# Reordering of the shared-KV and query low-rank stage across the engines, with an earlier split of the sample value weights

A Trainium2 kernel in raw Bass, reviewed for correctness before it was run.

## The reference

~~~python
import jax, jax.numpy as jnp
from jax import lax
import numpy as np
D_MODEL = 1024
BATCH = 1
SEQ = 512
DEPTH = 2
DEC_BATCH = 8
DEC_SEQ = 4
PAST_LEN = 4096
PAGE_SIZE = 128
N_A_LAYERS = DEPTH // 2
N_B_LAYERS = DEPTH - N_A_LAYERS
CONV_WIDTH = 31
D_FF = 4 * D_MODEL
N_HEADS = 8
QK_NOPE_DIM = 128
QK_ROPE_DIM = 64
V_HEAD_DIM = 128
Q_LORA = 768
KV_LORA = 256
ROPE_BASE = 10000.0
Q_BLOCK = 128
RMS_EPS = 1e-6
LN_EPS = 1e-5
ATTN_SCALE = (QK_NOPE_DIM + QK_ROPE_DIM) ** -0.5
kernel_name = 'yoco_conformer_conv_mla_decoder_step'
def rmsnorm(x, g):
    xf = x.astype(jnp.float32)
    y = xf * lax.rsqrt(jnp.mean(xf * xf, axis=-1, keepdims=True) + RMS_EPS)
    return (y * g.astype(jnp.float32)).astype(x.dtype)
def layernorm(x, g, b):
    xf = x.astype(jnp.float32)
    mu = jnp.mean(xf, axis=-1, keepdims=True)
    xc = xf - mu
    var = jnp.mean(xc * xc, axis=-1, keepdims=True)
    return (xc * lax.rsqrt(var + LN_EPS) * g.astype(jnp.float32) + b.astype(jnp.float32)).astype(x.dtype)
def rope_tables(pos):
    inv = 1.0 / (ROPE_BASE ** (jnp.arange(0, QK_ROPE_DIM, 2, dtype=jnp.float32) / QK_ROPE_DIM))
    ang = pos.astype(jnp.float32)[:, None] * inv[None, :]
    return jnp.cos(ang), jnp.sin(ang)
def apply_rope(x, cos, sin):
    xf = x.astype(jnp.float32)
    half = QK_ROPE_DIM // 2
    x1, x2 = xf[..., :half], xf[..., half:]
    return jnp.concatenate([x1 * cos - x2 * sin, x2 * cos + x1 * sin], axis=-1).astype(x.dtype)
def conv_module(h, hist, w_pw1, b_pw1, w_dw, b_dw, g_ln, b_ln, w_pw2, b_pw2):
    a = h @ w_pw1 + b_pw1
    u = a[..., :D_MODEL] * jax.nn.sigmoid(a[..., D_MODEL:])
    ext = jnp.concatenate([hist.astype(u.dtype), u], axis=1)
    v = lax.conv_general_dilated(ext, w_dw[:, None, :], (1,), 'VALID',
                                 dimension_numbers=('NWC', 'WIO', 'NWC'),
                                 feature_group_count=D_MODEL) + b_dw
    v = layernorm(v, g_ln, b_ln)
    y = jax.nn.silu(v) @ w_pw2 + b_pw2
    return y, ext[:, -(CONV_WIDTH - 1):]
def squared_relu_mlp(h, w_up, w_down):
    return jnp.square(jax.nn.relu(h @ w_up)) @ w_down
def shared_kv(x, cos, sin, g_kv_in, w_dkv, g_ckv, w_kr):
    hn = rmsnorm(x, g_kv_in)
    ckv = rmsnorm(hn @ w_dkv, g_ckv)
    kpe = apply_rope(hn @ w_kr, cos, sin)
    return ckv, kpe
def mla_queries(h, cos, sin, w_dq, g_q, w_uq, w_qr, w_uk):
    n, t, _ = h.shape
    cq = rmsnorm(h @ w_dq, g_q)
    q_nope = (cq @ w_uq).reshape(n, t, N_HEADS, QK_NOPE_DIM)
    q_pe = apply_rope((cq @ w_qr).reshape(n, t, N_HEADS, QK_ROPE_DIM), cos[:, None, :], sin[:, None, :])
    q_lat = jnp.einsum('nthd,lhd->nthl', q_nope, w_uk)
    return q_lat, q_pe
def prompt_attention(q_lat, q_pe, ckv, kpe):
    n, s, h, l = q_lat.shape
    nb = s // Q_BLOCK
    ql = q_lat.reshape(n, nb, Q_BLOCK, h, l).transpose(1, 0, 2, 3, 4)
    qp = q_pe.reshape(n, nb, Q_BLOCK, h, QK_ROPE_DIM).transpose(1, 0, 2, 3, 4)
    k_pos = jnp.arange(s)
    def block(args):
        qlb, qpb, start = args
        sc = (jnp.einsum('nqhl,nkl->nhqk', qlb, ckv) + jnp.einsum('nqhr,nkr->nhqk', qpb, kpe)).astype(jnp.float32) * ATTN_SCALE
        q_pos = start + jnp.arange(Q_BLOCK)
        mask = k_pos[None, :] <= q_pos[:, None]
        p = jax.nn.softmax(jnp.where(mask, sc, -jnp.inf), axis=-1).astype(ckv.dtype)
        return jnp.einsum('nhqk,nkl->nqhl', p, ckv)
    out = lax.map(block, (ql, qp, jnp.arange(nb) * Q_BLOCK))
    return out.transpose(1, 0, 2, 3, 4).reshape(n, s, h, l)
def sample_attention(q_lat, q_pe, ckv_new, kpe_new, cache_ckv, cache_kpe, page_table):
    t = q_lat.shape[1]
    causal = jnp.arange(t)[None, :] <= jnp.arange(t)[:, None]
    def one(args):
        ql, qp, cn, kn, pages = args
        cp = cache_ckv[pages].reshape(-1, KV_LORA)
        kp = cache_kpe[pages].reshape(-1, QK_ROPE_DIM)
        n_past = cp.shape[0]
        s_past = (jnp.einsum('thl,pl->htp', ql, cp) + jnp.einsum('thr,pr->htp', qp, kp)).astype(jnp.float32) * ATTN_SCALE
        s_new = (jnp.einsum('thl,sl->hts', ql, cn) + jnp.einsum('thr,sr->hts', qp, kn)).astype(jnp.float32) * ATTN_SCALE
        s_new = jnp.where(causal, s_new, -jnp.inf)
        p = jax.nn.softmax(jnp.concatenate([s_past, s_new], axis=-1), axis=-1).astype(cp.dtype)
        return jnp.einsum('htp,pl->thl', p[..., :n_past], cp) + jnp.einsum('hts,sl->thl', p[..., n_past:], cn)
    return lax.map(one, (q_lat, q_pe, ckv_new, kpe_new, page_table))
def setup_inputs(seed: int = 0) -> dict:
    key = jax.random.key(seed)
    ks = iter(jax.random.split(key, 40))
    f32 = jnp.float32
    n_pages = PAST_LEN // PAGE_SIZE
    n_used = DEC_BATCH * n_pages
    n_phys = (n_used * 5) // 4
    def nrm(shape, scale):
        return jax.random.normal(next(ks), shape, f32) * scale
    def gain(shape):
        return 1.0 + nrm(shape, 0.05)
    na, nbl = N_A_LAYERS, N_B_LAYERS
    d = D_MODEL
    page_table = jax.random.permutation(next(ks), n_phys)[:n_used].reshape(DEC_BATCH, n_pages).astype(jnp.int32)
    return {
        'x_prompt': nrm((BATCH, SEQ, d), 1.0),
        'x_sample': nrm((DEC_BATCH, DEC_SEQ, d), 1.0),
        'state_conv': nrm((na, DEC_BATCH, CONV_WIDTH - 1, d), 0.5),
        'cache_ckv': nrm((n_phys, PAGE_SIZE, KV_LORA), 1.0),
        'cache_kpe': nrm((n_phys, PAGE_SIZE, QK_ROPE_DIM), 1.0),
        'page_table': page_table,
        'g_mix': gain((DEPTH, d)),
        'g_ffn': gain((DEPTH, d)),
        'w_up': nrm((DEPTH, d, D_FF), d ** -0.5),
        'w_down': nrm((DEPTH, D_FF, d), 0.5 * D_FF ** -0.5),
        'w_pw1': nrm((na, d, 2 * d), d ** -0.5),
        'b_pw1': nrm((na, 2 * d), 0.02),
        'w_dw': nrm((na, CONV_WIDTH, d), CONV_WIDTH ** -0.5),
        'b_dw': nrm((na, d), 0.02),
        'g_cln': gain((na, d)),
        'b_cln': nrm((na, d), 0.02),
        'w_pw2': nrm((na, d, d), d ** -0.5),
        'b_pw2': nrm((na, d), 0.02),
        'g_kv_in': gain((d,)),
        'w_dkv': nrm((d, KV_LORA), d ** -0.5),
        'g_ckv': gain((KV_LORA,)),
        'w_kr': nrm((d, QK_ROPE_DIM), d ** -0.5),
        'w_uk': nrm((KV_LORA, N_HEADS, QK_NOPE_DIM), KV_LORA ** -0.5),
        'w_uv': nrm((KV_LORA, N_HEADS, V_HEAD_DIM), KV_LORA ** -0.5),
        'w_dq': nrm((nbl, d, Q_LORA), d ** -0.5),
        'g_q': gain((nbl, Q_LORA)),
        'w_uq': nrm((nbl, Q_LORA, N_HEADS * QK_NOPE_DIM), Q_LORA ** -0.5),
        'w_qr': nrm((nbl, Q_LORA, N_HEADS * QK_ROPE_DIM), Q_LORA ** -0.5),
        'w_o': nrm((nbl, N_HEADS * V_HEAD_DIM, d), (N_HEADS * V_HEAD_DIM) ** -0.5),
        'g_final': gain((d,)),
    }
def reference(x_prompt, x_sample, state_conv, cache_ckv, cache_kpe, page_table,
              g_mix, g_ffn, w_up, w_down,
              w_pw1, b_pw1, w_dw, b_dw, g_cln, b_cln, w_pw2, b_pw2,
              g_kv_in, w_dkv, g_ckv, w_kr, w_uk, w_uv,
              w_dq, g_q, w_uq, w_qr, w_o, g_final):
    def run(x, hist, cos, sin, attend):
        n, t, _ = x.shape
        new_hist = []
        ckv = None
        kpe = None
        for l in range(DEPTH):
            h = rmsnorm(x, g_mix[l])
            if l < N_A_LAYERS:
                y, nh = conv_module(h, hist[l], w_pw1[l], b_pw1[l], w_dw[l], b_dw[l],
                                    g_cln[l], b_cln[l], w_pw2[l], b_pw2[l])
                new_hist.append(nh)
            else:
                j = l - N_A_LAYERS
                q_lat, q_pe = mla_queries(h, cos, sin, w_dq[j], g_q[j], w_uq[j], w_qr[j], w_uk)
                o_lat = attend(q_lat, q_pe, ckv, kpe)
                o = jnp.einsum('nthl,lhv->nthv', o_lat, w_uv).reshape(n, t, N_HEADS * V_HEAD_DIM)
                y = o @ w_o[j]
            x = x + y
            x = x + squared_relu_mlp(rmsnorm(x, g_ffn[l]), w_up[l], w_down[l])
            if l == N_A_LAYERS - 1:
                ckv, kpe = shared_kv(x, cos, sin, g_kv_in, w_dkv, g_ckv, w_kr)
        return rmsnorm(x, g_final), jnp.stack(new_hist, axis=0), ckv, kpe
    s = x_prompt.shape[1]
    cos_p, sin_p = rope_tables(jnp.arange(s))
    hist_p = jnp.zeros((N_A_LAYERS, x_prompt.shape[0], CONV_WIDTH - 1, D_MODEL), x_prompt.dtype)
    y_prompt, conv_p, ckv_p, kpe_p = run(x_prompt, hist_p, cos_p, sin_p, prompt_attention)
    past_len = page_table.shape[1] * cache_ckv.shape[1]
    cos_s, sin_s = rope_tables(past_len + jnp.arange(x_sample.shape[1]))
    def attend_sample(q_lat, q_pe, ckv_new, kpe_new):
        return sample_attention(q_lat, q_pe, ckv_new, kpe_new, cache_ckv, cache_kpe, page_table)
    y_sample, conv_s, ckv_s, kpe_s = run(x_sample, state_conv, cos_s, sin_s, attend_sample)
    return (y_prompt, y_sample, conv_p, ckv_p, kpe_p, conv_s, ckv_s, kpe_s)
_drawn_inputs = setup_inputs
def setup_inputs(seed=0):
    import zlib
    import numpy as np
    out = dict(_drawn_inputs(seed))
    spreads = {}
    factors = {'cache_ckv': 2.77,
     'cache_kpe': 5.254,
     'b_pw1': 2.716,
     'b_cln': 4.382,
     'b_pw2': 2.711,
     'g_q': 8.0}
    for name, (base, spread) in spreads.items():
        noise = np.random.default_rng([zlib.crc32(name.encode()), seed]).standard_normal(out[name].shape)
        drawn = base * np.exp(spread * noise) if base else spread * noise
        out[name] = __import__('jax').numpy.asarray(drawn.astype(out[name].dtype))
    for name, factor in factors.items():
        out[name] = (out[name] * factor).astype(out[name].dtype)
    return out
~~~

## The kernel before

This version passed the check below.

Parts that the change does not touch are left out, as marked.

~~~python
from contextlib import ExitStack
import concourse.bass as bass
import numpy as np
from concourse import mybir
F32 = mybir.dt.float32
F32R = mybir.dt.float32r
I32 = mybir.dt.int32
ALU = mybir.AluOpType
ACT = mybir.ActivationFunctionType
AX = mybir.AxisListType
P = 128
D = 1024
DC = D // P
NP = 512
NB, NT = 8, 4
NS = NB * NT
T = NP + NS
HALF = T // 2
FF = 4096
FB = FF // D
TAPS = 31
HIST = TAPS - 1
TP = [8] * (DC - 2) + [12, 15]
NH = 8
ROPE = 64
QL, KL = 768, 256
QC, KC = QL // P, KL // P
PAST, PAGE = 4096, 128
PAGES = PAST // PAGE
RPC = 8
CK = P * RPC
CPS = PAST // CK
NCH = NB * CPS
CB = 4
KG = 9
SCALE = float((P + ROPE) ** -0.5)
BIG = 3.0e38
RMS_EPS, LN_EPS = 1e-6, 1e-5
ROPE_BASE = 10000.0
# ... lines 40 to 45 left out
NVEC = at
# ... lines 47 to 50 left out
NCON = at
# ... lines 52 to 119 left out
def decoder_program(nc, xT, hist, vecs, cons, rope_tab, rows0, page_table, cache_ckv, cache_kpe, w_pw1, w_pw2, w_up, w_down,
# ... lines 121 to 123 left out
    NU = len(units)
# ... lines 125 to 128 left out
    U_UVS, U_WO = at_u["uvs", 0, 0], at_u["wo", 0, 0]
    ML = [U_PW2 + DC, U_WO + DC]
    MB = [units[m].block for m in ML]
    PER = 2 * DC
    LASTF = [m + (FB - 1) * PER for m in ML]
    with ExitStack() as ctx:
        def sb(name, shape, dt=F32, to=ctx):
            return to.enter_context(nc.sbuf_tensor(name, shape, dt))
        def sem(name):
            return ctx.enter_context(nc.semaphore(name))
# ... lines 139 to 154 left out
        ps = ctx.enter_context(nc.psum_tensor("ps", [P, 8, 512], F32))
# ... lines 156 to 257 left out
        RING = (0, 1, 2, 7)
        SUMS = ps[:, 6:8, 0:HALF]
        CONV = ps[:, 4, :]
        POFF = [0, P, 3 * P, 6 * P]
        TOFF = [0, 4 * P, 7 * P, 9 * P]
        TW = [4 * P, 3 * P, 2 * P, P]
        PSN = 2 * P
# ... lines 265 to 278 left out
        NORMS = [DC, DC, DC, DC, KC, QC, DC, DC]
        PROJ = [at_u["uq", h, 0] for h in range(NH)]
        ABS = [[at_u["uk", h, c] for c in range(KC)] for h in range(NH)]
        block = ctx.enter_context(nc.Block())
        @block.sync
        def _(sp):
# ... lines 285 to 287 left out
            def load(n, split=None, f=None):
                b, name, i = blocks[n], blocks[n]["name"], blocks[n]["n"]
                if split is not None:
                    sp.wait_ge(w_lo, split)
                if name == "pw1":
                    parts = [(j * P, w_pw1[:, j * D + i * P:j * D + (i + 1) * P]) for j in range(2)]
# ... lines 294 to 304 left out
                for col, w in parts:
                    sp.dma_start(place_of(n)[:, :, col:col + w.shape[1]],
                                 w.rearrange("(c p) m -> p c m", p=P)).then_inc(w_in[n % 2], 16)
            def split(n):
                return blocks[n - 2]["last"] + 1 if n >= 2 else None
            sp.dma_start(vec[:, :], vecs).then_inc(s_vec, 16)
            load(0)
            for i in range(4):
                sp.dma_start(x[:, 2 * i:2 * i + 2, :], xT[:, 2 * i:2 * i + 2, :]).then_inc(s_x[i], 16)
            sp.dma_start(con[:, :], cons).then_inc(s_con, 16)
            load(1)
            sp.dma_start(exs[:, :, :, 0:HIST].rearrange("p c b t -> p (c b) t"),
                         hist.rearrange("p c b t -> p (c b) t")).then_inc(s_hist, 16)
            sp.dma_start(pt[:, :], page_table).then_inc(s_idx, 16)
            sp.dma_start(r0[:, :], rows0).then_inc(s_idx, 16)
            sp.dma_start(wuv[:, :, :, :], w_uv.rearrange("(c p) h v -> p c h v", p=P)).then_inc(s_att, 16)
            for n in range(2, MB[0]):
                load(n, split(n))
            sp.wait_ge(u_out, 2 * DC)
            sp.dma_start(o_convp, ext[:, :, NP:NP + HIST]).then_inc(s_out, 16)
            sp.dma_start(o_convs.rearrange("p c b t -> p (c b) t"),
                         exs[:, :, :, NT:NT + HIST].rearrange("p c b t -> p (c b) t")).then_inc(s_out, 16)
            def mlp(layer):
                with sp.Fori(0, FB - 1) as f:
                    for j in range(DC):
                        load(MB[layer] + j, f * PER + (ML[layer] + 2 * j - 2), f)
                for j in range(DC):
                    n = MB[layer] + (FB - 1) * DC + j
                    load(n, split(n), FB - 1)
            mlp(0)
            sp.wait_ge(s_out, 32)
            sp.dma_start(wuk[:, :, :], w_ukT).then_inc(s_att, 16)
            sp.dma_start(rope[:, :, :], rope_tab).then_inc(s_att, 16)
            for n in range(MB[0] + FB * DC, units[U_WO].block):
                if blocks[n]["name"] == "uq" and blocks[n]["n"] == 0:
                    sp.wait_ge(lo, 5 * DC + FB * DC + 3)
                    sp.dma_start(o_ckv, kv[:, 0:KC, :]).then_inc(s_out, 16)
                    sp.dma_start(o_kpe, kv[0:ROPE, KC, :]).then_inc(s_out, 16)
                load(n, split(n))
            sp.wait_ge(vs_lo, 2 * (NCH - CB + 1))
            sp.wait_ge(kt_mm, 5 * (NCH - CB + 1))
            for n in range(units[U_WO].block, MB[1]):
                load(n, split(n))
            mlp(1)
            for c in range(DC):
                sp.wait_ge(y_out, c + 1)
                sp.dma_start(o_y[:, c, :], yo[:, c, :]).then_inc(s_out, 16)
            sp.wait_ge(s_out, 64 + 16 * DC)
        @block.gpsimd
        def _(pool):
            pf = nc.gpsimd
            def low(u, written=None):
                pool.wait_ge(w_hi, u + 1 if written is None else written)
                pf.tensor_tensor(weight(wl, u), weight_raw(u), f32(weight(wh, u)), ALU.subtract).then_inc(w_lo, 1)
            def mlp(layer):
                with pool.Fori(0, FB - 1) as i:
                    for j in range(PER):
                        low(ML[layer] + j, i * PER + (ML[layer] + j + 1))
                for j in range(PER):
                    low(LASTF[layer] + j)
            low(0)
            low(1)
            low(2)
            pool.wait_ge(s_idx, 32)
            for k in range(CPS):
# ... lines 370 to 374 left out
            for c in range(DC):
                if c > 0:
                    low(2 * c + 2)
                low(2 * c + 3)
                pool.wait_ge(u_out, 2 * c + 2)
                w = vec[:, VEC["w_dw"] + c * TAPS:VEC["w_dw"] + (c + 1) * TAPS].unsqueeze(1).to_broadcast([P, NB, TAPS])
# ... lines 381 to 406 left out
            for u in range(LASTF[0] + PER, U_UVS):
                low(u)
                if u == PROJ[NH - 1]:
                    pool.wait_ge(pool_at, CPS + NB)
                    pool.wait_ge(w_lo, u + 1)
                    gather(0)
            pool.wait_ge(freed, U_UVS)
            for j in range(1, CB):
                gather(j)
# ... lines 416 to 427 left out
        def _(act):
# ... lines 429 to 432 left out
            def load_roots():
                af.activation(eps[:, 2:3], eps[:, 0:1], ACT.Sqrt).then_inc(act_at, 1)
                own()
            def high(u, landed=None, over=None):
                un = units[u]
                if un.block is None:
# ... lines 439 to 443 left out
                af.activation(weight(wh, u), weight_raw(u), ACT.Copy).then_inc(w_hi, 1)
            def ahead(u):
                if u + 2 < NU and u + 2 not in (U_UVS, U_UVS + 1):
                    high(u + 2)
            def split_hi(dst, a, scale=1.0):
                af.activation(dst, a, ACT.Copy, scale=scale).then_inc(hi, 1)
            nsq = [0]
            def square(a):
                lo_sq()
                af.activation(sq[:, nsq[0] % 2, :], a, ACT.Square).then_inc(sq_out, 1)
# ... lines 454 to 458 left out
            def rotate():
                for k in range(4):
                    af.activation(t1[32 * k:32 * k + 32, :], t0[32 * (k ^ 1):32 * (k ^ 1) + 32, :], ACT.Copy).then_inc(rot, 1)
            act.wait_ge(setup, 2)
            load_roots()
# ... lines 464 to 470 left out
            for c in range(DC):
                square(x[:, c, :])
            ahead(0)
            root_of(D)
            act.wait_ge(s_con, 16)
            for c in range(DC):
                if c > 0:
                    ahead(2 * c)
                if c >= 2:
                    act.wait_ge(conv_mm, c - 1)
                for k in range(TP[c]):
                    af.activation(diag[:, c % 2, k, :], ident, ACT.Copy, scale=V("w_dw", c * TAPS + k)).then_inc(diag_out, 1)
                ahead(2 * c + 1)
                gate_()
                af.activation(t1[:, :], t1[:, :], ACT.Sigmoid, bias=V("b_pw1", DC + c)).then_inc(gate, 1)
            load_roots()
            for c in range(DC):
                sq_in()
                square(v[:, c, :])
            root_of(D, 1)
            y_ = Seq(act, y_in)
            for c in range(DC):
                y_()
                t = (t0, t1)[c % 2][:, :]
                af.activation(t, t, ACT.Silu, bias=V("b_cln", c), scale=V("g_cln", c)).then_inc(act_at, 1)
                own()
                split_hi(mh[:, c, :], t)
            def new_x(u, dst, g):
                ahead(u)
                c = units[u].n
                act.wait_ge(freed, u + 1)
                split_hi(dst[:, c, :], x[:, c, :], V(g, c))
                square(x[:, c, :])
            for c in range(DC):
                new_x(U_PW2 + c, xh, "g_ffn0")
            root_of(D)
            def mlp(layer):
                with act.Fori(0, FB - 1) as i:
                    src_.enter(i, DC)
                    for j in range(PER):
                        u2 = ML[layer] + j + 2
                        high(u2, i * (DC // 2 * 16) + blocks[units[u2].block]["landed"], i * PER + (u2 - 1))
                        if j < DC:
                            src_()
                            split_hi(mh[:, j, :], t1[:, :])
                src_.leave(FB - 1)
                for j in range(DC):
                    ahead(LASTF[layer] + j)
                    src_()
                    split_hi(mh[:, j, :], t1[:, :])
            mlp(0)
            for c in range(DC):
                new_x(LASTF[0] + DC + c, xh, "g_kv")
            root_of(D)
            act.wait_ge(mm, U_KV)
            for c in range(DC):
                split_hi(mh[:, c, :], x[:, c, :], V("g_mix1", c))
            for c in range(KC):
                ahead(U_KV + c)
                act.wait_ge(freed, U_KV + c + 1)
                square(kv[:, c, :])
            ahead(U_KR)
            act.wait_ge(freed, U_KR + 1)
            rotate()
            root_of(KL, 0, rk[:, :])
            for c in (2, 0, 1):
                src_()
                split_hi(kh[:, c, :], kv[:, c, :])
            vt_ = Seq(act, vt_mm)
            for g in range(2):
                vt_()
                af.activation(vh[:, 2 * g:2 * g + 2, :].rearrange("p a b -> p (a b)"), ps[:, 4 + g, :], ACT.Copy).then_inc(vt_hi, 1)
            vt_()
            af.activation(v_new[:, 0, :], ps[0:NS, 6, 0:KL], ACT.Copy).then_inc(vt_hi, 1)
            act.wait_ge(lo, 5 * DC + FB * DC + 3)
            af.activation(k_new[:, :, 0, :], f32(kh[:, :, NP:T]), ACT.Copy).then_inc(kcopy, 1)
            af.activation(k_new[:, :, 1, :], f32(kl[:, :, NP:T]), ACT.Copy).then_inc(kcopy, 1)
            for c in range(QC):
                ahead(U_DQ + c)
                act.wait_ge(freed, U_DQ + c + 1)
                square(t0[:, :])
                split_hi(xh[:, c, :], t0[:, :], V("g_q", c))
            root_of(QL)
            LO_AT = 5 * DC + FB * DC + 3 + QC
            def project(h):
                ahead(PROJ[h])
                act.wait_ge(freed, PROJ[h] + 1)
                split_hi(xh[:, QC + 1, :], t0[:, :])
                if h % 2 == 0:
                    ahead(PROJ[h] + 1)
            def rotary(h):
                if h % 2 == 0:
                    src_()
                    split_hi(xh[:, QC, :], t0[:, :])
            def rotary_samples(h):
                if h % 2 == 0:
                    act.wait_ge(lo, LO_AT + h + h // 2 + 2)
                    for e in range(2):
                        for part, a in enumerate((xh, xl)):
                            for half in range(2):
                                af.activation(
                                    qs[64 * half:64 * half + 64, 2, :, part, NT * (h + e):NT * (h + e + 1)],
                                    f32(a[64 * e:64 * e + 64, QC, NP:T]).rearrange("p (b t) -> p b t", t=NT),
                                    ACT.Copy).then_inc(kcopy, 1)
            def absorb(h):
                for c, u in enumerate(ABS[h]):
                    ahead(u)
                    act.wait_ge(mm, u + 1)
                    bank = 2 * (u % 2)
# ... lines 580 to 582 left out
                if h % 2 == 0:
                    act.wait_ge(freed, at_u["qr", h // 2, 0] + 1)
                    rotate()
            max_, pt_, pv_ = Seq(act, sc_max), Seq(act, pt_mm), Seq(act, pv_mm)
# ... lines 587 to 597 left out
            for h in range(NH):
# ... lines 599 to 617 left out
                act.wait_ge(mm, u + 1)
                af.activation(mh[:, h, 0:NP], ps[:, 2 * (u % 2), :], ACT.Copy).then_inc(uv_hi, 1)
                if h + 1 < NH:
                    softmax(2)
                    softmax(3)
                    rotary_samples(h + 1)
            act.wait_ge(freed, U_UVS)
            kt_, ks_, kn_, kp_, ko_ = (Seq(act, s) for s in (kt_mm, ks_mm, kn_mm, kp_mm, ko_mm))
            slo_, olo_, kmax = Seq(act, ks_sum, 2), Seq(act, ko_sum, 1), Seq(act, ks_max)
            ring = [0]
            def keys(j, groups):
                if j >= NCH:
                    return
                for g in groups:
                    n = 5 * j + g
                    if n >= KG:
                        act.wait_ge(ks_mm, 2 * ((n - KG) // 5) + (2 if (n - KG) % 5 > 1 else 1))
                    kt_()
                    af.activation(kslot(0, n), ps[:, RING[ring[0] % 4], :], ACT.Copy).then_inc(kt_hi, 1)
# ... lines 637 to 648 left out
            keys(0, range(5))
            for j in range(NCH + 4):
                keys(j + 1, (0, 1))
                if 1 <= j <= NCH:
                    i = j - 1
                    w = CK + NS * (i % CPS == CPS - 1)
# ... lines 655 to 660 left out
                if j > CPS and j % CPS == 2:
                    act.wait_ge(e_wn, j // CPS)
                    af.activation(wn[NS:2 * NS, :], wn[0:NS, :], ACT.Copy).then_inc(e_dup, 1)
                if 2 <= j <= NCH + 1:
                    ko_()
                    olo_()
                    af.activation(olo[:, :], ps[0:2 * NS, 6, 0:KL], ACT.Copy).then_inc(ko_lo, 1)
                if j < NCH:
                    scores_low(0)
                keys(j + 1, (2,))
                if 1 <= j <= NCH:
                    kp_()
                    if j >= 2:
                        act.wait_ge(ko_mm, j - 1)
                    af.activation(pts[:, 0:RPC, 0, :], ps[:, 5, 0:RPC * NS].rearrange("p (r q) -> p r q", q=NS),
                                  ACT.Copy).then_inc(kp_hi, 1)
                    if j % CPS == 0:
                        af.activation(pts[0:NS, RPC, 0, :], ps[0:NS, 5, PSN:PSN + NS], ACT.Copy).then_inc(kp_hi, 1)
                if j < NCH:
                    scores_low(1)
                    if j % CPS == CPS - 1:
                        kn_()
                        af.activation(slon[:, :], ps[NS:2 * NS, RING[ring[0] % 4], 0:NS], ACT.Copy).then_inc(kn_lo, 1)
                        ring[0] += 1
                if j > CPS and j % CPS == 3:
                    act.wait_ge(e_mm, j // CPS)
                    b = j // CPS - 1
                    af.activation(osh[:, :, :, NT * b:NT * b + NT].rearrange("p c h t -> p (c h) t"),
                                  ps[:, RING[ring[0] % 4], 0:KC * NS].rearrange("p (a t) -> p a t", t=NT), ACT.Copy).then_inc(e_hi, 1)
                    ring[0] += 1
                keys(j + 1, (3,))
                keys(j + 1, (4,))
                if j < NCH:
                    values_high(j, 0)
                    values_high(j, 1)
            high(U_UVS)
            high(U_UVS + 1)
            for n in range(NH // 4):
                u = U_UVS + n
                act.wait_ge(mm, u + 1)
                af.activation(mh[:, 4 * n:4 * n + 4, NP:T], ps[:, 2 * (u % 2), 0:4 * NS].rearrange("p (h s) -> p h s", s=NS), ACT.Copy).then_inc(uv_hi, 1)
            for n in range(NH // 4):
                ahead(U_UVS + n)
            for c in range(DC):
                new_x(U_WO + c, xh2, "g_ffn1")
            root_of(D)
            mlp(1)
            for c in range(DC):
                u = LASTF[1] + DC + c
                ahead(u)
                act.wait_ge(freed, u + 1)
                square(x[:, c, :])
            root_of(D)
        @block.vector
        def _(dve):
            df = nc.vector
            hi_, sq_, root_, own = Seq(dve, hi), Seq(dve, sq_out), Seq(dve, root), Seq(dve, dve_at)
            nsq = [0]
            def link(ins):
                ins.then_inc(dve_at, 1)
                own()
            nlo = [0]
            def low(dst, a, high, scale=None):
                nlo[0] += 1
                hi_()
                if scale is None:
                    df.tensor_tensor(dst, a, f32(high), ALU.subtract).then_inc(lo, 1)
                else:
                    df.scalar_tensor_tensor(dst, a, scale, f32(high), ALU.mult, ALU.subtract).then_inc(lo, 1)
            def low_done():
                dve.wait_ge(lo, nlo[0])
            def add_square(begin):
                sq_()
                a = sq[:, nsq[0] % 2, :]
# ... lines 735 to 740 left out
            def reciprocal(to=None):
                root_()
                r = to or rstd[:, :]
                link(df.reciprocal(r, r))
            def scaled(u, dst):
                dve.wait_ge(mm, u + 1)
                df.tensor_tensor(halves(dst), acc_of(u), halves(rstd[:, :]), ALU.mult).then_inc(freed, 1)
                dve.wait_ge(freed, u + 1)
            df.memset(eps[:, 0:1], RMS_EPS).then_inc(setup, 1)
            df.memset(eps[:, 1:2], LN_EPS).then_inc(setup, 1)
            link(df.memset(ext[:, :, 0:HIST], 0.0))
            dve.wait_ge(s_vec, 16)
            for c in range(DC):
                low(xl[:, c, :], x[:, c, :], xh[:, c, :], V("g_mix0", c))
            for c in range(DC):
                add_square(c == 0)
# ... lines 757 to 765 left out
            def gated(c):
                dve.wait_ge(gate, c + 1)
                df.scalar_tensor_tensor(ext[:, c, HIST:], t0[:, 0:NP], V("b_pw1", c), t1[:, 0:NP], ALU.add, ALU.mult).then_inc(u_out, 1)
                df.scalar_tensor_tensor(exs[:, c, :, HIST:], t0[:, NP:T].rearrange("p (b t) -> p b t", t=NT), V("b_pw1", c),
                                        t1[:, NP:T].rearrange("p (b t) -> p b t", t=NT), ALU.add, ALU.mult).then_inc(u_out, 1)
# ... lines 771 to 800 left out
            dve.wait_ge(mean_mm, 1)
            link(df.tensor_scalar(halves(t0[:, :]), SUMS, 1.0 / D, None, ALU.mult))
            for c in range(DC):
                df.tensor_tensor(v[:, c, :], v[:, c, :], t0[:, :], ALU.subtract).then_inc(sq_src, 1)
            nsq[0] += DC
            sq_(DC)
            reciprocal()
            def normed_v(c):
                df.tensor_tensor((t0, t1)[c % 2][:, :], v[:, c, :], rstd[:, :], ALU.mult).then_inc(y_in, 1)
            normed_v(0)
            for c in range(DC):
                if c + 1 < DC:
                    low_done()
                    normed_v(c + 1)
                low(ml[:, c, :], (t0, t1)[c % 2][:, :], mh[:, c, :])
            def new_x(u, dst, high, g, bias=None):
                c = units[u].n
                dve.wait_ge(mm, u + 1)
                if bias is None:
                    df.tensor_tensor(halves(x[:, c, :]), acc_of(u), halves(x[:, c, :]), ALU.add).then_inc(freed, 1)
                else:
                    df.scalar_tensor_tensor(halves(x[:, c, :]), acc_of(u), V(bias, c), halves(x[:, c, :]), ALU.add, ALU.add).then_inc(freed, 1)
                dve.wait_ge(freed, u + 1)
                low(dst[:, c, :], x[:, c, :], high[:, c, :], V(g, c))
                add_square(c == 0)
            for c in range(DC):
                new_x(U_PW2 + c, xl, xh, "g_ffn0", "b_pw2")
            reciprocal()
            def up(u, j, over=None):
                over = u + 1 if over is None else over
                dve.wait_ge(mm, over)
                df.tensor_tensor(halves(t0[:, :]), acc_of(u), halves(rstd[:, :]), ALU.mult).then_inc(freed, 1)
                dve.wait_ge(freed, over)
                df.scalar_tensor_tensor(t1[:, :], t0[:, :], 0.0, t0[:, :], ALU.max, ALU.mult).then_inc(src, 1)
                low(ml[:, j, :], t1[:, :], mh[:, j, :])
            def down(u, c, over=None):
                dve.wait_ge(mm, u + 1 if over is None else over)
                df.tensor_tensor(halves(x[:, c, :]), acc_of(u), halves(x[:, c, :]), ALU.add).then_inc(freed, 1)
            def mlp(layer):
                with dve.Fori(0, FB - 1) as i:
                    hi_.enter(i, DC)
                    for j in range(DC):
                        up(ML[layer] + j, j, i * PER + (ML[layer] + j + 1))
                    for j in range(DC):
                        down(ML[layer] + DC + j, j, i * PER + (ML[layer] + DC + j + 1))
                hi_.leave(FB - 1)
                nlo[0] += (FB - 2) * DC
                for j in range(DC):
                    up(LASTF[layer] + j, j)
            mlp(0)
            for c in range(DC):
                new_x(LASTF[0] + DC + c, xl, xh, "g_kv")
            reciprocal()
            for c in range(DC):
                low(ml[:, c, :], x[:, c, :], mh[:, c, :], V("g_mix1", c))
            for c in range(KC):
                scaled(U_KV + c, kv[:, c, :])
                add_square(c == 0)
            nrot = [0]
            def turn(dst):
                nrot[0] += 4
                dve.wait_ge(s_att, 48)
                dve.wait_ge(rot, nrot[0])
                df.tensor_tensor(t1[:, :], t1[:, :], sin, ALU.mult).then_inc(dve_at, 1)
                df.tensor_tensor(t0[:, :], t0[:, :], cos, ALU.mult).then_inc(dve_at, 1)
                own(2)
                df.tensor_tensor(dst, t0[:, :], t1[:, :], ALU.add).then_inc(src, 1)
            scaled(U_KR, t0[:, :])
            turn(kv[:, 2, :])
            reciprocal(rk[:, :])
            for c in range(KC):
                df.scalar_tensor_tensor(kv[:, c, :], kv[:, c, :], V("g_ckv", c), rk[:, :], ALU.mult, ALU.mult).then_inc(src, 1)
            for c in (2, 0, 1):
                low(kl[:, c, :], kv[:, c, :], kh[:, c, :])
            for g in range(2):
                dve.wait_ge(vt_hi, g + 1)
                a = vh[:, 2 * g:2 * g + 2, :].rearrange("p a b -> p (a b)")
                df.tensor_tensor(vl[:, 2 * g:2 * g + 2, :].rearrange("p a b -> p (a b)"), ps[:, 4 + g, :], f32(a), ALU.subtract).then_inc(vt_lo, 1)
            dve.wait_ge(vt_hi, 3)
            df.tensor_tensor(v_new[:, 1, :], ps[0:NS, 6, 0:KL], f32(v_new[:, 0, :]), ALU.subtract).then_inc(vt_lo, 1)
            for c in range(QC):
                scaled(U_DQ + c, t0[:, :])
                low(xl[:, c, :], t0[:, :], xh[:, c, :], V("g_q", c))
                add_square(c == 0)
            reciprocal()
            def project(h):
                scaled(PROJ[h], t0[:, :])
                low(xl[:, QC + 1, :], t0[:, :], xh[:, QC + 1, :])
                low_done()
            def rotary(h):
                if h % 2 == 0:
                    turn(t0[:, :])
                    low(xl[:, QC, :], t0[:, :], xh[:, QC, :])
                    low_done()
            qhi_ = Seq(dve, q_hi)
            def absorb(h):
                if h % 2 == 0:
                    scaled(at_u["qr", h // 2, 0], t0[:, :])
                for c, u in enumerate(ABS[h]):
                    bank = 2 * (u % 2)
                    qhi_(2)
                    df.tensor_tensor(ql[:, c, :], ps[:, bank, :], f32(qh[:, c, :]), ALU.subtract)
                    df.tensor_tensor(qs[:, c, :, 1, NT * h:NT * h + NT], ps[:, bank + 1, 0:NS].rearrange("p (b t) -> p b t", t=NT),
                                     f32(qs[:, c, :, 0, NT * h:NT * h + NT]), ALU.subtract).then_inc(freed, 1)
            sc_, exp_, pth_, pvh_ = Seq(dve, sc_mm), Seq(dve, pr_exp), Seq(dve, pt_hi), Seq(dve, pv_hi)
            def prob(i):
# ... lines 907 to 921 left out
            nuv = [0]
            def uv(u, dst, high, n):
                nuv[0] += 1
                dve.wait_ge(uv_hi, nuv[0])
                a = ps[:, 2 * (u % 2), 0:n]
                if units[u].kind == "uvs":
                    a = a.rearrange("p (h s) -> p h s", s=NS)
                df.tensor_tensor(dst, a, f32(high), ALU.subtract).then_inc(freed, 1)
            project(0)
            absorb(0)
# ... lines 932 to 934 left out
            for h in range(NH):
# ... lines 936 to 951 left out
                if h + 1 < NH:
                    softmax((2, 3))
            dve.wait_ge(freed, U_UVS)
            kth_, ksl_, knl_, ksx_, kph_, kol_ = (Seq(dve, s) for s in (kt_hi, ks_lo, kn_lo, ks_exp, kp_hi, ko_lo))
            ring = [0]
# ... lines 957 to 1037 left out
            for c in range(DC):
                u = LASTF[1] + DC + c
                dve.wait_ge(mm, u + 1)
                df.tensor_tensor(halves(x[:, c, :]), acc_of(u), halves(x[:, c, :]), ALU.add).then_inc(freed, 1)
                add_square(c == 0)
            reciprocal()
# ... lines 1044 to 1046 left out
        def _(pe):
# ... lines 1048 to 1050 left out
            def begin(u, split=None, free=None):
                pe.wait_ge(w_lo, u + 1 if split is None else split)
                if u >= 2:
                    pe.wait_ge(freed, u - 1 if free is None else free)
            def product(u, ah, al, fresh=False, split=None, free=None, cols=None):
                begin(u, split, free)
                hw, lw = weight(wh, u), weight(wl, u)
# ... lines 1058 to 1067 left out
            def sums():
# ... lines 1069 to 1073 left out
                m.then_inc(sum_mm, 1)
            def run(u0, n, ah, al, fresh=True):
                for j in range(n):
                    product(u0 + j, ah, al, fresh and j == 0)
# ... lines 1078 to 1087 left out
            def total(a, first, last):
                for h in range(2):
                    m = tf.matmul(ps[:, 6 + h, 0:HALF], ones, a[:, h * HALF:(h + 1) * HALF], start=first, stop=last)
                return m
            product(0, xh, xl, True)
            pe.wait_ge(s_con, 16)
            sums()
            product(1, xh, xl)
            for c in range(DC):
                if c + 1 < DC:
                    product(2 * c + 2, xh, xl)
                    product(2 * c + 3, xh, xl)
                tap_products(c)
                if c == 1:
                    root_()
                if c > 0:
                    pe.wait_ge(conv_used, c)
                    pe.wait_ge(taps_s, c)
                    total(v[:, c - 1, :], c == 1, False)
            pe.wait_ge(conv_used, DC)
            pe.wait_ge(taps_s, DC)
            total(v[:, DC - 1, :], False, True).then_inc(mean_mm, 1)
            for c in range(DC):
                pe.wait_ge(sq_out, DC + c + 1)
# ... lines 1112 to 1115 left out
            for c in range(DC):
                product(U_PW2 + c, mh, ml, c == 0)
            def mlp(layer, ah, al):
                product(ML[layer], ah, al, True)
                sums()
                for j in range(1, DC):
                    product(ML[layer] + j, ah, al)
                with pe.Fori(0, FB - 1) as i:
                    lo_.enter(i, DC)
                    for j in range(DC):
                        u = ML[layer] + DC + j
                        product(u, mh, ml, j == 0, i * PER + (u + 1), i * PER + (u - 1))
                    for j in range(DC):
                        u = ML[layer] + PER + j
                        product(u, ah, al, False, i * PER + (u + 1), i * PER + (u - 1))
                lo_.leave(FB - 1)
                for j in range(DC):
                    product(LASTF[layer] + DC + j, mh, ml, j == 0)
            mlp(0, xh, xl)
            product(U_KV, xh, xl, True)
            sums()
            product(U_KV + 1, xh, xl)
            product(U_KR, xh, xl)
            lo_(DC)
            product(U_DQ, mh, ml)
            sums()
            lo_(3)
            for i in range(4):
                for c in range(KC):
                    m = tf.transpose(ps[:, 4 + i // 2, (i % 2) * KL + c * P:(i % 2) * KL + (c + 1) * P], kv[:, c, i * P:(i + 1) * P], ident)
                if i % 2:
                    m.then_inc(vt_mm, 1)
            for c in range(KC):
                m = tf.transpose(ps[0:NS, 6, c * P:(c + 1) * P], kv[:, c, NP:T], ident)
            m.then_inc(vt_mm, 1)
            for c in range(1, QC):
                product(U_DQ + c, mh, ml)
            whole = [(0, slice(0, NP), NP), (1, slice(NP, T), NS)]
            def project(h):
                product(PROJ[h], xh, xl)
            def rotary(h):
                if h % 2 == 0:
                    product(at_u["qr", h // 2, 0], xh, xl)
            def absorb(h):
                lo_()
                for u in ABS[h]:
                    product(u, xh[:, QC + 1:QC + 2, :], xl[:, QC + 1:QC + 2, :], cols=whole)
            ptl_, pvl_ = Seq(pe, pt_lo), Seq(pe, pv_lo)
            def latent_scores(h, i):
                if i == 0:
                    pe.wait_ge(freed, ABS[h][-1] + 1)
                q, n = slice(i * P, (i + 1) * P), P * (i + 1)
                out = ps[:, 4 + i, 0:n]
                for c in range(KC):
                    tf.matmul(out, qh[:, c, q], kh[:, c, 0:n], start=(c == 0), stop=False)
                    tf.matmul(out, qh[:, c, q], kl[:, c, 0:n], start=False, stop=False)
                    tf.matmul(out, ql[:, c, q], kh[:, c, 0:n], start=False, stop=False)
            def rotary_scores(h, i):
                if i == 0 and h % 2 == 0:
                    lo_()
                r = slice(64 * (h % 2), 64 * (h % 2) + 64)
                q, n = slice(i * P, (i + 1) * P), P * (i + 1)
                out = ps[:, 4 + i, 0:n]
                tf.matmul(out, xh[r, QC, q], kh[r, 2, 0:n], start=False, stop=False)
                tf.matmul(out, xh[r, QC, q], kl[r, 2, 0:n], start=False, stop=False)
                tf.matmul(out, xl[r, QC, q], kh[r, 2, 0:n], start=False, stop=True).then_inc(sc_mm, 1)
            def scores(h, i):
                latent_scores(h, i)
                rotary_scores(h, i)
            product(PROJ[0], xh, xl, True)
            pe.wait_ge(vt_lo, 3)
            sums()
# ... lines 1188 to 1192 left out
            for h in range(NH):
# ... lines 1194 to 1229 left out
                if h + 1 < NH:
                    scores(h + 1, 3)
            pe.wait_ge(freed, U_UVS)
            pe.wait_ge(kcopy, 2 + 8 * NH // 2)
            cin, ring, turned = [0, 0, 0], [0], {}
# ... lines 1235 to 1251 left out
            def scores_s(j, g):
# ... lines 1253 to 1261 left out
                tf.matmul(out, qpart(2, b, r), kslot(0, 5 * j + 4)[r], start=False, stop=False)
                tf.matmul(out, qpart(2, b, r), kslot(1, 5 * j + 4)[r], start=False, stop=True).then_inc(ks_mm, 1)
            def scores_new(b):
                tb()
# ... lines 1266 to 1321 left out
            for n in range(NH // 4):
# ... lines 1323 to 1329 left out
                m.then_inc(mm, 1)
            pe.wait_ge(freed, U_WO)
            for c in range(DC):
                product(U_WO + c, mh, ml)
            mlp(1, xh2, xl2)
            sums()
def kernel(x_prompt, x_sample, state_conv, cache_ckv, cache_kpe, page_table, g_mix, g_ffn, w_up, w_down,
# ... lines 1337 to 1348 left out
    pos = np.concatenate([np.arange(NP), np.tile(PAST + np.arange(NT), NB)]).astype(np.float32)
    angle = np.tile(inv[:, None] * pos[None, :], (4, 1)).astype(np.float32)
# ... lines 1351 to 1371 left out
    aps = [nc.dram_tensor(k, a.shape, mybir.dt.from_np(a.dtype), kind="ExternalInput").ap() for k, a in ins.items()]
    aps += [nc.dram_tensor(k, s, F32, kind="ExternalOutput").ap() for k, s in outs.items()]
# ... lines 1374 to 1384 left out
~~~

## The change

The change fills idle time around the KV normalisation. The high/low splits for the query input are interleaved with the two KV units, and the first query low-rank chunk (`low_rank(0)`) is handled before the KV root. The tensor engine runs `product(U_DQ + 1, mh, ml)` before the KV transposes. The value weights for the samples are split as soon as the last cached-key scores are done, and the first two output-projection weights are prefetched inside the copy loop.

~~~diff
--- before.py
+++ after.py
@@ -336,9 +336,9 @@
             sp.dma_start(wuk[:, :, :], w_ukT).then_inc(s_att, 16)
             sp.dma_start(rope[:, :, :], rope_tab).then_inc(s_att, 16)
             for n in range(MB[0] + FB * DC, units[U_WO].block):
                 if blocks[n]["name"] == "uq" and blocks[n]["n"] == 0:
-                    sp.wait_ge(lo, 5 * DC + FB * DC + 3)
+                    sp.wait_ge(lo, 5 * DC + FB * DC + 4)
                     sp.dma_start(o_ckv, kv[:, 0:KC, :]).then_inc(s_out, 16)
                     sp.dma_start(o_kpe, kv[0:ROPE, KC, :]).then_inc(s_out, 16)
                 load(n, split(n))
             sp.wait_ge(vs_lo, 2 * (NCH - CB + 1))
@@ -522,17 +522,24 @@
             for c in range(DC):
                 new_x(LASTF[0] + DC + c, xh, "g_kv")
             root_of(D)
             act.wait_ge(mm, U_KV)
-            for c in range(DC):
-                split_hi(mh[:, c, :], x[:, c, :], V("g_mix1", c))
             for c in range(KC):
                 ahead(U_KV + c)
+                for k in range(c * DC // KC, (c + 1) * DC // KC):
+                    split_hi(mh[:, k, :], x[:, k, :], V("g_mix1", k))
+            for c in range(KC):
                 act.wait_ge(freed, U_KV + c + 1)
                 square(kv[:, c, :])
+            def low_rank(c):
+                ahead(U_DQ + c)
+                act.wait_ge(freed, U_DQ + c + 1)
+                split_hi(xh[:, c, :], t0[:, :], V("g_q", c))
+                square(t0[:, :])
             ahead(U_KR)
             act.wait_ge(freed, U_KR + 1)
             rotate()
+            low_rank(0)
             root_of(KL, 0, rk[:, :])
             for c in (2, 0, 1):
                 src_()
                 split_hi(kh[:, c, :], kv[:, c, :])
@@ -541,16 +548,13 @@
                 vt_()
                 af.activation(vh[:, 2 * g:2 * g + 2, :].rearrange("p a b -> p (a b)"), ps[:, 4 + g, :], ACT.Copy).then_inc(vt_hi, 1)
             vt_()
             af.activation(v_new[:, 0, :], ps[0:NS, 6, 0:KL], ACT.Copy).then_inc(vt_hi, 1)
-            act.wait_ge(lo, 5 * DC + FB * DC + 3)
+            act.wait_ge(lo, 5 * DC + FB * DC + 4)
             af.activation(k_new[:, :, 0, :], f32(kh[:, :, NP:T]), ACT.Copy).then_inc(kcopy, 1)
             af.activation(k_new[:, :, 1, :], f32(kl[:, :, NP:T]), ACT.Copy).then_inc(kcopy, 1)
-            for c in range(QC):
-                ahead(U_DQ + c)
-                act.wait_ge(freed, U_DQ + c + 1)
-                square(t0[:, :])
-                split_hi(xh[:, c, :], t0[:, :], V("g_q", c))
+            for c in range(1, QC):
+                low_rank(c)
             root_of(QL)
             LO_AT = 5 * DC + FB * DC + 3 + QC
             def project(h):
                 ahead(PROJ[h])
@@ -692,16 +696,17 @@
                 keys(j + 1, (4,))
                 if j < NCH:
                     values_high(j, 0)
                     values_high(j, 1)
-            high(U_UVS)
-            high(U_UVS + 1)
+                if j == NCH:
+                    act.wait_ge(ks_mm, 2 * NCH)
+                    high(U_UVS)
+                    high(U_UVS + 1)
             for n in range(NH // 4):
                 u = U_UVS + n
                 act.wait_ge(mm, u + 1)
                 af.activation(mh[:, 4 * n:4 * n + 4, NP:T], ps[:, 2 * (u % 2), 0:4 * NS].rearrange("p (h s) -> p h s", s=NS), ACT.Copy).then_inc(uv_hi, 1)
-            for n in range(NH // 4):
-                ahead(U_UVS + n)
+                ahead(u)
             for c in range(DC):
                 new_x(U_WO + c, xh2, "g_ffn1")
             root_of(D)
             mlp(1)
@@ -850,12 +855,13 @@
             mlp(0)
             for c in range(DC):
                 new_x(LASTF[0] + DC + c, xl, xh, "g_kv")
             reciprocal()
-            for c in range(DC):
-                low(ml[:, c, :], x[:, c, :], mh[:, c, :], V("g_mix1", c))
             for c in range(KC):
                 scaled(U_KV + c, kv[:, c, :])
+                for k in range(c * DC // KC, (c + 1) * DC // KC):
+                    low(ml[:, k, :], x[:, k, :], mh[:, k, :], V("g_mix1", k))
+            for c in range(KC):
                 add_square(c == 0)
             nrot = [0]
             def turn(dst):
                 nrot[0] += 4
@@ -864,25 +870,29 @@
                 df.tensor_tensor(t1[:, :], t1[:, :], sin, ALU.mult).then_inc(dve_at, 1)
                 df.tensor_tensor(t0[:, :], t0[:, :], cos, ALU.mult).then_inc(dve_at, 1)
                 own(2)
                 df.tensor_tensor(dst, t0[:, :], t1[:, :], ALU.add).then_inc(src, 1)
+            def low_rank(c):
+                scaled(U_DQ + c, t0[:, :])
+                low(xl[:, c, :], t0[:, :], xh[:, c, :], V("g_q", c))
             scaled(U_KR, t0[:, :])
             turn(kv[:, 2, :])
+            low_rank(0)
             reciprocal(rk[:, :])
             for c in range(KC):
                 df.scalar_tensor_tensor(kv[:, c, :], kv[:, c, :], V("g_ckv", c), rk[:, :], ALU.mult, ALU.mult).then_inc(src, 1)
+            add_square(True)
             for c in (2, 0, 1):
                 low(kl[:, c, :], kv[:, c, :], kh[:, c, :])
             for g in range(2):
                 dve.wait_ge(vt_hi, g + 1)
                 a = vh[:, 2 * g:2 * g + 2, :].rearrange("p a b -> p (a b)")
                 df.tensor_tensor(vl[:, 2 * g:2 * g + 2, :].rearrange("p a b -> p (a b)"), ps[:, 4 + g, :], f32(a), ALU.subtract).then_inc(vt_lo, 1)
             dve.wait_ge(vt_hi, 3)
             df.tensor_tensor(v_new[:, 1, :], ps[0:NS, 6, 0:KL], f32(v_new[:, 0, :]), ALU.subtract).then_inc(vt_lo, 1)
-            for c in range(QC):
-                scaled(U_DQ + c, t0[:, :])
-                low(xl[:, c, :], t0[:, :], xh[:, c, :], V("g_q", c))
-                add_square(c == 0)
+            for c in range(1, QC):
+                low_rank(c)
+                add_square(False)
             reciprocal()
             def project(h):
                 scaled(PROJ[h], t0[:, :])
                 low(xl[:, QC + 1, :], t0[:, :], xh[:, QC + 1, :])
@@ -1138,18 +1148,20 @@
             product(U_KR, xh, xl)
             lo_(DC)
             product(U_DQ, mh, ml)
             sums()
+            product(U_DQ + 1, mh, ml)
             lo_(3)
+            pe.wait_ge(lo, lo_.n + 1)
             for i in range(4):
                 for c in range(KC):
                     m = tf.transpose(ps[:, 4 + i // 2, (i % 2) * KL + c * P:(i % 2) * KL + (c + 1) * P], kv[:, c, i * P:(i + 1) * P], ident)
                 if i % 2:
                     m.then_inc(vt_mm, 1)
             for c in range(KC):
                 m = tf.transpose(ps[0:NS, 6, c * P:(c + 1) * P], kv[:, c, NP:T], ident)
             m.then_inc(vt_mm, 1)
-            for c in range(1, QC):
+            for c in range(2, QC):
                 product(U_DQ + c, mh, ml)
             whole = [(0, slice(0, NP), NP), (1, slice(NP, T), NS)]
             def project(h):
                 product(PROJ[h], xh, xl)
~~~

## The check

The check is the build for the chip, then a run in the instruction-level simulator with its race detector on. The run must end, and the outputs must be finite and agree with the reference within bounds. The ways it can end:

A. it passes
B. a data race: two accesses to the same memory (SBUF, PSUM or DRAM) that nothing orders, a PSUM bank conflict among them
C. a semaphore race: a wait that different increments can meet, or an increment or clear that is not ordered with a wait and can change what the wait sees
D. deadlock or hang: instructions wait on each other for ever, whether the build finds the cycle, the simulator stops, or the run times out
E. NaN or inf turns up in an output or on the way
F. wrong values: finite, but they differ from the reference by more than the check allows
G. a read of memory that was never written or still holds another tile's data, or an access out of bounds
H. the build refuses the kernel: no space, an operand or instruction that the hardware rules do not allow, or a check of the builder such as low-precision accumulation
I. the chip stops the program with an error

## The review, before the run

**Order of `lo` and `hi`.** Let B = 5·DC + FB·DC, the count after the `g_mix1` lows. The vector engine now issues dq0 (B+1), kl 2, 0, 1 (B+2 to B+4), then dq1 to dq5 (B+5 to B+9). The scalar engine issues `split_hi` in the same order, so `hi_` stays paired.
- The output DMA and `k_new` now wait for B+4, the last kl low.
- The tensor engine's `lo_(3)` brings `lo_.n` to B+3, and `pe.wait_ge(lo, lo_.n + 1)` waits for B+4.
- If the fresh `PROJ[0]` product waits once per chunk, chunk c waits for B+4+c, exactly dq c's low for c ≥ 1. `LO_AT` uses the unchanged total.

**Squares.** The order kv0, kv1, dq0 to dq5 is the same on both engines. `add_square(True)` follows `reciprocal(rk[:, :])`, which waits for the root and so for the KV sum matmul. The accumulator is not restarted under that matmul. The dq0 square reuses kv0's slot, which is consumed before `turn`.

**PSUM.** `product(U_DQ + 1)` needs `freed >= U_DQ`, so U_KR is evacuated first. The bank 6 transposes wait for B+4, which follows the root's read of `SUMS`.

**`xh`, `mh`.** dq0's split waits for `freed` U_DQ+1, which follows the U_DQ product and so the U_KR product, the last reader of the old `xh`. `mh` is still guarded by `act.wait_ge(mm, U_KV)`.

**Deadlock.** `ahead(U_KV)` needs product U_KV, and `ahead(U_KV + 1)` needs U_KV+1. Neither depends on the pending `g_mix1` splits. `low_rank(0)` on the scalar engine needs `scaled(U_DQ)`, which needs from the scalar engine only work already issued, `rotate()` included. The sync engine's later `lo` value depends on weights loaded before uq 0. No cycle found.

**Sample value weights.** `act.wait_ge(ks_mm, 2 * NCH)` covers all cached-key scores, and the Pool low follows through `w_hi`. This is safe if `wh` and `wl` overlap only the key slots; that layout is not shown. `ahead(u)` waits for its own unit's product, and its weight load does not depend on the second copy.

**`t0` against the scalar engine.** The square now follows the split. `low` waits only for the split, but the next write of `t0` comes after an `add_square`, which waits for `sq_out`. For dq0 that is `add_square(True)`. Safe.

**`t0` within the vector engine: least trust.** `turn(kv[:, 2, :])` ends with `df.tensor_tensor(dst, t0[:, :], t1[:, :], ALU.add).then_inc(src, 1)`, which reads `t0`. The vector engine never waits for that `src`. Formerly `reciprocal(rk[:, :])` came next. Its `link` waits for a later completion on the same engine, and the kl lows added a chain through `src` and `hi`.

Now the next instruction is `low_rank(0)`, whose `scaled(U_DQ + c, t0[:, :])` overwrites all of `t0`. Its only wait is `mm >= U_DQ + 1`. That product needs the `g_mix1` lows, `w_lo >= U_DQ + 1` and `freed >= U_DQ - 1`. All of these can be met before the rotary add finishes. The final `own(2)` is before the add, so it orders only the two multiplications.

No semaphore therefore orders the read of `t0` before its overwrite. The existing code guards this same-engine pattern: `project` and `rotary` end with `low_done()`, and the `normed_v` loop calls it before rewriting a buffer that its own earlier `low` reads. The dq loop has `add_square` between the low and the next write; its body is hidden, but back-to-back in-place adds need a completion wait there. No visible vector-engine pair in the old code lacks such an order.

If the detector holds same-engine pipelined instructions to that rule, this pair is reported. If it treats a later write on an in-order engine as ordered behind an earlier read, nothing else found here breaks.

**Numerics.** The arithmetic and accumulation order are unchanged.

A 0.37, B 0.49, C 0.03, D 0.04, E 0.01, F 0.03, G 0.01, H 0.02, I 0.00.

Forecast: B

## The result

The version failed with a data race.

~~~text
RaceCondition: Single-core race (core 0)
WRITE(t0) without proper synchronization with prior op READ(t0) which is DVE instruction #453, but this WRITE is only synchronized with DVE instructions through #452.
Prior Instruction I-4588 : DVE TensorTensor wait:S[dve_at]>=189 out=[dt.float32@kv_set+1088:[[1632, 128], [1, 544]]] in=[dt.float32@t0_set:[[544, 128], [1, 544]], dt.float32@t1_set:[[544, 128], [1, 544]]] op=AluOpType.add  update:S[src]++1
Current Instruction I-4590 : DVE TensorTensor wait:S[mm]>=92 out=[dt.float32@t0_set:[[544, 128], [1, 544]]] in=[dt.float32@ps_set+1024:[[4096, 128], [512, 2], [1, 272]], dt.float32@rstd_set:[[544, 128], [1, 544]]] op=AluOpType.mult  update:S[freed]++1
~~~

## The repair

A later version passed the same check. Against the failing version:

~~~diff
--- before.py
+++ after.py
@@ -870,18 +870,19 @@
                 df.tensor_tensor(t1[:, :], t1[:, :], sin, ALU.mult).then_inc(dve_at, 1)
                 df.tensor_tensor(t0[:, :], t0[:, :], cos, ALU.mult).then_inc(dve_at, 1)
                 own(2)
                 df.tensor_tensor(dst, t0[:, :], t1[:, :], ALU.add).then_inc(src, 1)
             def low_rank(c):
                 scaled(U_DQ + c, t0[:, :])
                 low(xl[:, c, :], t0[:, :], xh[:, c, :], V("g_q", c))
             scaled(U_KR, t0[:, :])
             turn(kv[:, 2, :])
+            dve.wait_ge(src, FB * DC + 1)
             low_rank(0)
             reciprocal(rk[:, :])
             for c in range(KC):
                 df.scalar_tensor_tensor(kv[:, c, :], kv[:, c, :], V("g_ckv", c), rk[:, :], ALU.mult, ALU.mult).then_inc(src, 1)
             add_square(True)
             for c in (2, 0, 1):
                 low(kl[:, c, :], kv[:, c, :], kh[:, c, :])
             for g in range(2):
                 dve.wait_ge(vt_hi, g + 1)
~~~

## Why

**The pair.** `turn(kv[:, 2, :])` ends with `df.tensor_tensor(dst, t0[:, :], t1[:, :], ALU.add).then_inc(src, 1)`. This add reads all of `t0`. The change put `low_rank(0)` directly after it, and its first step is `scaled(U_DQ + c, t0[:, :])`, which writes all of `t0`. Both run on the vector engine. No wait between them covers the completion of the add.

**Matching the message.** The prior instruction writes `kv_set+1088` with row length 1632. That is 2 · 544 in a row of 3 · 544, so it is `kv[:, 2, :]`. It is an add that updates `src`, so it is the last line of `turn`.

The current instruction waits for `mm` >= 92. The units count out as follows:
- `pw1` has 2·DC = 16 and `pw2` has 8, so `ML[0]` is 24.
- The MLP takes FB·PER = 4 · 16 = 64, so `U_KV` is 88.
- KC = 2 makes `U_KR` 90 and `U_DQ` 91.

`dve.wait_ge(mm, u + 1)` with u = 91 gives 92. The PSUM offset 1024 is bank 2, which fits an odd unit. So this is `scaled(U_DQ, t0[:, :])` inside `low_rank(0)`.

**Why nothing orders them.** `own(2)` stands before the add, so it proves completion only up to the two multiplications. This fits "only synchronized with DVE instructions through #452", with the add as #453. The wait on `mm` leads to a matrix product that does not depend on the rotary add. The wait at the end of `scaled`, `dve.wait_ge(freed, u + 1)`, comes after the write and is too late.

**Why the old version passed.** Between the two stood `reciprocal(rk[:, :])`, whose `link` waits for a later instruction of the same engine to complete. The first kl `low` stood there as well. It waits for the scalar engine's `split_hi(kh[:, c, :], ...)` for chunk 2, which follows that engine's `src_()` on the rotary add. Moving the first query chunk ahead of both removed that order.

**The repair.** It is one line, `dve.wait_ge(src, FB * DC + 1)`, between `turn(kv[:, 2, :])` and `low_rank(0)`. In the code printed, `src` rises FB·DC = 32 times in the first MLP's `up` calls, and the rotary add makes it 33. The wait therefore passes only when the add has finished reading `t0`. In the code printed it waits only for instructions already issued on the same engine, so it closes no cycle. It cures the missing order and does not merely quiet the detector, because it waits for the very read that was named.

**What had nothing to do with it.** The repair keeps the other parts of the change: the interleaved `g_mix1` splits, the `+ 4` waits on `lo`, `product(U_DQ + 1, mh, ml)` before the transposes, the `ks_mm` wait before `high(U_UVS)`, and `ahead(u)` in the copy loop. The repaired version passed with all of them in place.

**Not settled.** The failing version stopped at the race, so whether its output values would have been right is not shown. The lines left out could also increment `src`, but the repaired run passing agrees with the count of 33.

## On a chip

Harm is not shown. The Trainium skill's page "VectorE: DVE Perf Modes" measures a same-engine read that follows a write too closely and comes back stale, and it says the pipeline drain is no data-visibility fence. It gives no measurement of one instruction's write that follows an earlier instruction's read of the same buffer, so whether a chip would ever overwrite `t0` before the add had read it stays open.

## The review in hindsight

The review was right in cause, place and letter. The deciding step was to ask, for the moved `low_rank(0)`, what now stands between the last read of `t0` in `turn` and its overwrite. It found "Its only wait is `mm >= U_DQ + 1`" and traced that this product's inputs do not include the rotary add. It also saw that "The final `own(2)` is before the add, so it orders only the two multiplications", which agrees with the tool's #452 against #453.

It then tested whether the checker cares about same-engine pairs by looking at the old code: `low_done()` before `normed_v(c + 1)` and at the end of `project`. Both guard a write after the engine's own read. That evidence was good, and the run confirmed it. The review left 0.37 on a pass because it held open that an in-order engine might count as ordered.

## What to carry to other kernels

When work is moved earlier on an engine, list the scratch buffers it overwrites and find the last instruction that read each one, on the same engine too. Then name the wait that covers that read's completion. A wait placed before the read, or after the new write, does not count. The instructions that used to stand in between may have supplied the order by accident, through a completion wait or through a chain by way of another engine. Under the race detector, program order on the vector engine did not replace a semaphore wait.
